# A change to a kernel

A Trainium2 kernel in Tile. Each change is traced through the code before it is run; then its result is given, and at the end why.

## The inputs

From the reference program:

~~~python
D_MODEL = 1024
BATCH = 1
SEQ = 1024
DEPTH = 2
CHUNK = 64
N_META = 16
N_PAD = CHUNK - N_META
N_MIXERS = 2
RMS_EPS = 1e-6
L2_EPS = 1e-6
GDN_QK_HEADS = 8
GDN_V_HEADS = 16
GDN_HEAD_DIM = 128
GDN_CONV = 4
GDN_KEY_DIM = GDN_QK_HEADS * GDN_HEAD_DIM
GDN_VAL_DIM = GDN_V_HEADS * GDN_HEAD_DIM
GDN_QKV_DIM = 2 * GDN_KEY_DIM + GDN_VAL_DIM
GDN_IN = GDN_QKV_DIM + GDN_VAL_DIM + 2 * GDN_V_HEADS
ML_HEADS = 4
ML_QK_DIM = 128
ML_V_DIM = 256
ML_GATE_CAP = 15.0
ML_QK_TOT = ML_HEADS * ML_QK_DIM
ML_V_TOT = ML_HEADS * ML_V_DIM
ML_IN = 2 * ML_QK_TOT + 2 * ML_V_TOT + 2 * ML_HEADS
FFN_DIM = 2816
FFN_CONV = 3
N_GDN_LAYERS = (DEPTH + 1) // 2
N_ML_LAYERS = DEPTH // 2
kernel_name = "hybrid_gdn_mlstm_convffn_trunk"
_drawn_inputs = setup_inputs
def setup_inputs(seed: int = 0) -> dict:
    key = jax.random.key(seed)
    ks = jax.random.split(key, 20)
    f32 = jnp.float32
    nrm = lambda k, shape, s: jax.random.normal(k, shape, f32) * s
    x = nrm(ks[0], (BATCH, SEQ, D_MODEL), 1.0)
    meta_tokens = nrm(ks[1], (N_META, D_MODEL), 1.0)
    norm_w = 1.0 + nrm(ks[2], (DEPTH, 4, D_MODEL), 0.05)
    gdn_w_in = nrm(ks[3], (N_GDN_LAYERS, D_MODEL, GDN_IN), D_MODEL ** -0.5)
    gdn_conv_w = nrm(ks[4], (N_GDN_LAYERS, GDN_CONV, GDN_QKV_DIM), GDN_CONV ** -0.5)
    gdn_a_log = jnp.log(jax.random.uniform(ks[5], (N_GDN_LAYERS, GDN_V_HEADS), f32, 1.0, 16.0))
    dt = jnp.exp(jax.random.uniform(ks[6], (N_GDN_LAYERS, GDN_V_HEADS), f32, np.log(1e-3), np.log(1e-1)))
    gdn_dt_bias = dt + jnp.log(-jnp.expm1(-dt))
    gdn_norm_w = 1.0 + nrm(ks[7], (N_GDN_LAYERS, GDN_HEAD_DIM), 0.05)
    gdn_w_out = nrm(ks[8], (N_GDN_LAYERS, GDN_VAL_DIM, D_MODEL), GDN_VAL_DIM ** -0.5)
    ml_w_in = nrm(ks[9], (N_ML_LAYERS, D_MODEL, ML_IN), D_MODEL ** -0.5)
    ig_b = nrm(ks[10], (N_ML_LAYERS, ML_HEADS), 0.1)
    fg_b = jnp.linspace(3.0, 6.0, ML_HEADS, dtype=f32)[None] + nrm(ks[11], (N_ML_LAYERS, ML_HEADS), 0.1)
    ml_gate_b = jnp.concatenate([ig_b, fg_b], -1)
    ml_norm_w = 1.0 + nrm(ks[12], (N_ML_LAYERS, ML_V_TOT), 0.05)
    ml_w_out = nrm(ks[13], (N_ML_LAYERS, ML_V_TOT, D_MODEL), ML_V_TOT ** -0.5)
    ffn_w_up = nrm(ks[14], (DEPTH, D_MODEL, 2 * FFN_DIM), D_MODEL ** -0.5)
    ffn_conv_w = nrm(ks[15], (DEPTH, FFN_CONV, 2 * FFN_DIM), FFN_CONV ** -0.5)
    ffn_conv_b = nrm(ks[16], (DEPTH, 2 * FFN_DIM), 0.01)
    ffn_w_down = nrm(ks[17], (DEPTH, FFN_DIM, D_MODEL), FFN_DIM ** -0.5)
    return {"x": x, "meta_tokens": meta_tokens, "norm_w": norm_w,
            "gdn_w_in": gdn_w_in, "gdn_conv_w": gdn_conv_w, "gdn_a_log": gdn_a_log,
            "gdn_dt_bias": gdn_dt_bias, "gdn_norm_w": gdn_norm_w, "gdn_w_out": gdn_w_out,
            "ml_w_in": ml_w_in, "ml_gate_b": ml_gate_b, "ml_norm_w": ml_norm_w, "ml_w_out": ml_w_out,
            "ffn_w_up": ffn_w_up, "ffn_conv_w": ffn_conv_w, "ffn_conv_b": ffn_conv_b, "ffn_w_down": ffn_w_down}
def setup_inputs(seed=0):
    import zlib
    import numpy as np
    out = dict(_drawn_inputs(seed))
    spreads = {}
    factors = {'ffn_conv_b': 4.202}
    for name, (base, spread) in spreads.items():
        noise = np.random.default_rng([zlib.crc32(name.encode()), seed]).standard_normal(out[name].shape)
        drawn = base * np.exp(spread * noise) if base else spread * noise
        out[name] = __import__('jax').numpy.asarray(drawn.astype(out[name].dtype))
    for name, factor in factors.items():
        out[name] = (out[name] * factor).astype(out[name].dtype)
    return out
~~~

## The kernel

This version passes the check below. Parts that the changes do not touch are left out, as marked.

~~~python
from itertools import islice
import numpy as np
import concourse.bass as bass
import concourse.tile as tile
from concourse import mybir
from concourse.masks import make_identity
F32 = mybir.dt.float32
F32R = mybir.dt.float32r
F16 = mybir.dt.float16
AF = mybir.ActivationFunctionType
ALU = mybir.AluOpType
PSUM = bass.MemoryType.PSUM
DRAM = bass.MemoryType.DRAM
P = 128
D = 1024
KD = D // P
SEQ = 1024
NMETA = 16
NTOK = NMETA + SEQ
BS = 348
NB = 3
TP = NB * BS
CH = 116
NC_B = BS // CH
NCH = TP // CH
NQK = 8
NV = 16
GDN_COLS = 6176
GDN_T = 48
ML_H = 4
ML_T = 24
FFN = 2816
NF = FFN // P
EPS = 1e-6
LEVELS = (2, 4, 8, 16, 32, 64)
def weave(*parts):
    live = [[g, max(n, 1), 0] for g, n in parts]
    while live:
        p = min(live, key=lambda p: (p[2] + 0.5) / p[1])
        try:
            next(p[0])
            p[2] += 1
        except StopIteration:
            live.remove(p)
def run(g):
    for _ in g:
        pass
class Trunk:
    def __init__(self, tc, a):
        self.tc, self.nc, self.a = tc, tc.nc, a
    def page(self, tag, name, bufs, dt=F32):
        return self.pool.tile([P, BS], dt, tag=tag, name=name, bufs=bufs)
    def split_weights(self, src, name, km=None, cols=P):
        nc = self.nc
        n = km[0] * km[1] if km else KD
        hi = self.pw.tile([P, KD, P], F32R, tag="whi", name=f"whi_{name}")[:, :, :cols]
        lo = self.pw.tile([P, KD, P], F32R, tag="wlo", name=f"wlo_{name}")[:, :, :cols]
        half = n // 2
        for i in range(2):
            sl = slice(i * half, (i + 1) * half)
            raw = self.pw.tile([P, KD // 2, P], F32, tag="raw", name=f"raw_{name}_{i}", bufs=2)[:, :half, :cols]
            if km:
                kh = km[0] // 2
                nc.sync.dma_start(raw.rearrange("p (k m) c -> p k m c", k=kh), src[:, i * kh : (i + 1) * kh])
            else:
                nc.sync.dma_start(raw, src[:, sl])
            nc.scalar.copy(hi[:, sl], raw)
            nc.gpsimd.tensor_tensor(lo[:, sl], raw, hi[:, sl].bitcast(F32), ALU.subtract)
        return hi, lo
    def split_act(self, src, hi, lo, lo_engine=None):
        nc = self.nc
        nc.scalar.copy(hi, src)
        (lo_engine or nc.vector).tensor_tensor(lo, src, hi.bitcast(F32), ALU.subtract)
    def mm3(self, out, w, x, k0, start, stop):
        nc = self.nc
        nc.tensor.matmul(out, w[0], x[0], start=start, stop=False)
        nc.tensor.matmul(out, w[0], x[1], start=False, stop=False)
        nc.tensor.matmul(out, w[1], x[0], start=False, stop=stop)
    def project(self, w, b, name, rows=P):
        ps = self.ps.tile([P, 512], F32, tag="pj", name=f"pj_{name}_{b}", bufs=2)
        for k in range(KD):
            self.mm3(ps[:rows, :BS], (w[0][:, k, :], w[1][:, k, :]), self.x[b][k], k, k == 0, k == KD - 1)
        return ps[:rows, :BS]
    def rstd(self, ps, scale, eps, name, tag="rs", bufs=2):
        nc = self.nc
        t = self.page(tag, f"rs_{name}", bufs)
        nc.scalar.activation(t, ps, AF.Ln, bias=self.const(eps), scale=scale)
        nc.scalar.activation(t, t, AF.Exp, scale=-0.5)
        return t
    def const(self, v):
        return self.consts[v]
    def scratch(self, name):
        return self.page("ast", name, 3)
    def feature_sum(self, pages, name):
        nc = self.nc
        ps = self.ps.tile([P, 512], F32, tag="sp", name=f"fs_{name}", bufs=2)
        for m in range(0, len(pages), 2):
            sq = [self.scratch(f"sq_{name}_{m + i}") for i in range(2)]
            for i in range(2):
                nc.scalar.activation(sq[i], pages[m + i], AF.Square)
            nc.gpsimd.tensor_tensor(sq[0], sq[0], sq[1], ALU.add)
            nc.tensor.matmul(ps[:, :BS], self.ones, sq[0], start=m == 0, stop=m + 2 == len(pages))
        return ps[:, :BS]
    def pre_norm(self, hs, b, row, name):
        nc = self.nc
        out = []
        for m in range(KD):
            hi = self.page("A", f"xh_{name}_{b}_{m}", 48, F32R)
            lo = self.page("A", f"xl_{name}_{b}_{m}", 48, F32R)
            w = self.nw[:, row, m : m + 1]
            nc.scalar.activation(hi, hs[m], AF.Copy, scale=w)
            nc.vector.scalar_tensor_tensor(lo, hs[m], w, hi.bitcast(F32), ALU.mult, ALU.subtract)
            out.append((hi, lo))
        return out, self.rstd(self.feature_sum(hs, f"{name}{b}"), 1.0 / D, EPS, f"{name}{b}", "rx", 3)
    def boundary(self, mix, b, post, pre, name):
        nc = self.nc
        hs = []
        for m in range(KD):
            h = self.fp.tile([P, BS], F32, tag="hs", name=f"hs_{name}_{b}_{m}", bufs=KD)
            nc.sync.dma_start(h, self.hs_src[b][m])
            hs.append(h)
        r = self.rstd(self.feature_sum(mix, f"o{name}{b}"), 1.0 / D, EPS, f"o{name}{b}")
        last = pre is None
        new_src = []
        for m in range(KD):
            nc.vector.scalar_tensor_tensor(mix[m], mix[m], self.nw[:, post, m : m + 1], r, ALU.mult, ALU.mult)
            (nc.vector if m % 2 else nc.gpsimd).tensor_tensor(hs[m], hs[m], mix[m], ALU.add)
            if last:
                t0 = max(NMETA - b * BS, 0)
                t1 = min(NTOK - b * BS, BS)
                o0 = b * BS + t0 - NMETA
                nc.sync.dma_start(self.a["out"][m * P : (m + 1) * P, o0 : o0 + t1 - t0], hs[m][:, t0:t1])
            else:
                d = self.pd.tile([P, BS], F32, tag=f"hs_{name}_{b}_{m}", name=f"hsd_{name}_{b}_{m}", bufs=1)
                nc.sync.dma_start(d, hs[m])
                new_src.append(d)
        if last:
            return None
        self.new_src.append(new_src)
        return self.pre_norm(hs, b, pre, name)
    def out_group(self, g, ks, last, w, inputs, acc, name, post, pre, tag):
        nc = self.nc
        n = len(ks)
        def slab(mp):
            t = self.split_weights(
                w[ks[0] : ks[0] + n, :, 2 * mp : 2 * mp + 2, :].rearrange("k p m c -> p k m c"), f"{name}{g}_{mp}", (n, 2)
            )
            return t
        def unit(b, m, t):
            ps = self.ps.tile([P, 512], F32, tag="pj", name=f"op_{name}_{g}_{b}_{m}", bufs=2)
            for i, k in enumerate(ks):
                self.mm3(ps[:, :BS], (t[0][:, 2 * i + m % 2, :], t[1][:, 2 * i + m % 2, :]), inputs(k, b), i, i == 0, i == n - 1)
            if g == 0:
                acc[b][m] = self.page(tag, f"acc_{name}_{b}_{m}", self.bufs[tag])
                nc.vector.tensor_copy(acc[b][m], ps[:, :BS])
            else:
                with self.tc.high_priority(3000 if last else 0):
                    nc.vector.tensor_tensor(acc[b][m], acc[b][m], ps[:, :BS], ALU.add)
        slabs = [slab(mp) for mp in range(KD // 2)]
        if last:
            self.new_src, nxt = [], []
            ins = nc.scalar.preload_act_table_set("natural_log_exp_and_others")
            self.order(ins, self.last_act)
        for b in range(NB):
            for m in range(KD):
                unit(b, m, slabs[m // 2])
                yield
            if last:
                nxt.append(self.boundary(acc[b], b, post, pre, name))
        if last:
            self.hs_src = self.new_src
            self.x, self.r = zip(*nxt) if pre is not None else (None, None)
    def gate_rows(self, w, b, name):
        row = self.core.tile([P, BS], F32, tag="e", name=f"grow_{name}_{b}", bufs=3)[:32]
        self.nc.vector.tensor_tensor(row, self.project(w, b, f"g{name}", rows=32), self.r[b][:32], ALU.mult)
        return row
    def gates_columns(self, rows, name):
        nc = self.nc
        cols = self.core.tile([CH, BS], F32, tag="att", name=f"gcol_{name}", bufs=4)[:, : NCH * 32]
        pt = self.ps.tile([P, 512], F32, tag="sp", name=f"gt_{name}", bufs=2)
        for c in range(NCH):
            row = rows[c // NC_B][:, c % NC_B * CH : (c % NC_B + 1) * CH]
            nc.tensor.transpose(pt[:CH, c * 32 : (c + 1) * 32], row, self.ident[:32, :32])
        nc.vector.tensor_copy(cols, pt[:CH, : NCH * 32])
        return cols.rearrange("p (c g) -> p c g", g=32)
    def pair(self, n, name, tag="att"):
        t = self.core.tile([CH, BS], F32, tag=tag, name=name, bufs=4)
        return t[:, :n], t[:, n : 2 * n]
    def log1p_exp_neg_abs(self, x, u, z, z2, p):
        nc = self.nc
        nc.scalar.activation(u, x, AF.Abs)
        nc.scalar.activation(u, u, AF.Exp, scale=-1.0)
        nc.vector.tensor_scalar(z, u, 2.0, None, ALU.add)
        nc.vector.reciprocal(z, z)
# ... lines 195 to 202 left out
    def decay_tables(self, g, li, n, name):
        nc = self.nc
        w = n * NCH
        mk = lambda s, p=CH: self.tp.tile([p, n, NCH], F32, tag=f"dt_{s}", name=f"dt_{s}_{name}", bufs=1)
        f = lambda t: t.rearrange("p h c -> p (h c)")
        pg = self.ps.tile([P, 512], F32, tag="sp", name=f"cum_{name}", bufs=2)
        nc.tensor.matmul(pg[:CH, :w], self.tri, g, start=True, stop=True)
        G, s1, nE, kt, gt = mk("G"), mk("s1"), mk("nE"), mk("kt"), mk("gt", P)
        nc.vector.tensor_copy(f(G), pg[:CH, :w])
        pl = self.ps.tile([P, 512], F32, tag="sp", name=f"tot_{name}", bufs=2)
        nc.tensor.matmul(pl[:, :w], self.ones[:CH, :], g, start=True, stop=True)
        nc.scalar.activation(f(gt), pl[:, :w], AF.Exp)
        nc.vector.tensor_tensor(f(s1), li, f(G), ALU.subtract)
        nc.vector.tensor_tensor(f(kt), pl[:CH, :w], f(s1), ALU.add)
        nc.scalar.activation(f(kt), f(kt), AF.Exp)
# ... lines 218 to 220 left out
    def decay_block(self, tb, li, h, b, name, rows_bias=None):
        nc = self.nc
        pr = self.ps.tile([P, 512], F32, tag="sp", name=f"row_{name}", bufs=2)
# ... lines 224 to 226 left out
        eG = self.core.tile([P, BS], F32, tag="e", name=f"eG_{name}", bufs=3)
        nc.scalar.activation(eG, pr[:, :BS], AF.Exp)
        E = self.core.tile([CH, BS], F32, tag="e", name=f"E_{name}", bufs=3)
# ... lines 230 to 235 left out
    def score_block(self, lhs, rhs, mask, name):
        nc = self.nc
        ps = self.ps.tile([P, 512], F32, tag="sp", name=f"sc_{name}", bufs=2)
        for c in range(NC_B):
            sl = slice(c * CH, (c + 1) * CH)
            nc.tensor.matmul(ps[:CH, sl], lhs[:, sl], rhs[:, sl], start=True, stop=True)
        out = self.core.tile([CH, BS], F32, tag=f"sc_{name[:2]}", name=f"scs_{name}", bufs=1)
        v = lambda t: t.rearrange("p (c i) -> p c i", c=NC_B)
        nc.vector.tensor_tensor(v(out), v(ps[:CH, :BS]), mask.unsqueeze(1).broadcast_to([CH, NC_B, CH]), ALU.mult)
        return out
    def gdn_gates(self, rows):
        nc = self.nc
        cols = self.gates_columns(rows, "gdn")
        w = NV * NCH
        hc = lambda t: t.rearrange("p (h c) -> p h c", c=NCH)
        swap = lambda lo: cols[:, :, lo : lo + NV].rearrange("p c h -> p h c")
        bx, ax = self.pair(w, "gd_x")
        u, z = self.pair(w, "gd_u")
        z2, p = self.pair(w, "gd_p")
        g, _ = self.pair(w, "gd_g", "qd")
        lb = self.tp.tile([CH, NV, NCH], F32, tag="lb", name="gd_lb", bufs=1)
# ... lines 257 to 259 left out
        lbf = lb.rearrange("p h c -> p (h c)")
        nc.vector.scalar_tensor_tensor(lbf, bx, 0.0, p, ALU.min, ALU.subtract)
        self.log1p_exp_neg_abs(ax, u, z, z2, p)
        nc.vector.scalar_tensor_tensor(g, ax, 0.0, p, ALU.max, ALU.add)
        nc.vector.tensor_tensor(hc(g), hc(g), self.nea.unsqueeze(2).broadcast_to([CH, NV, NCH]), ALU.mult)
        return lb, self.decay_tables(g, lbf, NV, "gdn")
    def gdn(self):
# ... lines 267 to 271 left out
        tiles = lambda h: [h, NQK + h, 2 * NQK + 2 * h, 2 * NQK + 2 * h + 1, 32 + 2 * h, 32 + 2 * h + 1]
        def project(n):
            h, part = divmod(n, NB)
            if part < 2:
                if h + 1 < NQK:
                    t = tiles(h + 1)
                    yield from self.gdn_project(h + 1, t[2 * part : 2 * part + 2], 2 * part)
                    if part == 1:
                        self.burst([y for i in range(4) for y in self.pages_of[h + 1, i]], self.last, AF.Silu)
            elif h + 1 < NQK:
                yield from self.gdn_project(h + 1, tiles(h + 1)[4:], 4)
                self.burst([y for i in (4, 5) for y in self.pages_of[h + 1, i]], self.last, AF.Silu)
        wg = self.split_weights(a["gdn_gate_w"], "gdn_gates", None, 32)
        t0 = tiles(0)
        ws = [self.split_weights(a["gdn_w_in"][t], f"gi{t}") for t in t0[:3]]
        rows = []
        for b in range(NB):
            rows.append(self.gate_rows(wg, b, "gdn"))
            for i in range(3):
                self.gdn_unit(0, i, t0[i], ws[i], b)
        lb, tb = self.gdn_gates(rows)
        run(self.gdn_project(0, t0[3:4], 3))
        self.burst([y for i in range(4) for y in self.pages_of[0, i]], self.last, AF.Silu)
        def first():
            yield from self.gdn_project(0, tiles(0)[4:], 4)
            self.burst([y for i in (4, 5) for y in self.pages_of[0, i]], self.last, AF.Silu)
        weave((self.gdn_prepare(0, tb, lb), 13), (first(), 6))
        out = self.gdn_out([0, 1, 2])
        for n in range(n_all):
            parts = [(self.gdn_recur(n, tb), 15)]
            if n + 1 < n_all:
                parts.insert(0, (self.gdn_prepare(n + 1, tb, lb), 13))
            if n:
                parts.append((self.gdn_finish(n - 1), 2))
            parts.append((project(n), 6) if n < n_all - NB else (islice(out, 16), 16))
            weave(*parts)
        weave((self.gdn_finish(n_all - 1), 2), (out, 24))
    def conv(self, pool, ps, y, taps, bias, key, b, name, bufs):
        nc = self.nc
        K = taps.shape[1]
        u = pool.tile([P, K - 1 + BS], F32, tag="u", name=f"u_{name}", bufs=bufs)
        nc.vector.tensor_tensor(u[:, K - 1 :], ps, self.r[b], ALU.mult)
        old = self.tails.pop(key, None)
        if old is None:
            nc.gpsimd.memset(u[:, : K - 1], 0.0)
        else:
            nc.gpsimd.tensor_copy(u[:, : K - 1], old)
        if b < NB - 1:
            tail = pool.tile([P, K - 1], F32, tag="tail", name=f"tail_{name}", bufs=6)
            nc.gpsimd.tensor_copy(tail, u[:, BS:])
            self.tails[key] = tail
        nc.scalar.activation(y, u[:, K - 1 :], AF.Identity, scale=taps[:, K - 1 : K], bias=0.0 if bias is None else bias)
        for j in range(K - 2, -1, -1):
            ins = nc.vector.scalar_tensor_tensor(y, u[:, j : j + BS], taps[:, j : j + 1], y, ALU.mult, ALU.add)
        return ins
    def gdn_unit(self, h, i, t, w, b):
        nc = self.nc
        ps = self.project(w, b, f"gi{t}")
        y = self.page("C", f"gy_{t}_{b}", self.c_pages)
        self.pages_of.setdefault((h, i), []).append(y)
        if i >= 4:
            self.last = nc.vector.tensor_tensor(y, ps, self.r[b], ALU.mult)
        else:
            self.last = self.conv(self.core, ps, y, self.cw[:, t, :], None, t, b, f"g{t}_{b}", 2)
    def gdn_project(self, h, tiles, i0):
        for i, t in enumerate(tiles):
            w = self.split_weights(self.a["gdn_w_in"][t], f"gi{t}")
            for b in range(NB):
                self.gdn_unit(h, i0 + i, t, w, b)
                yield
    def burst(self, pages, after, func):
        tc, nc = self.tc, self.nc
        with tc.high_priority(100000):
            prev = after
            for y in pages:
                ins = nc.scalar.activation(y, y, func)
                self.order(ins, prev)
                prev = ins
            self.last_act = nc.scalar.preload_act_table_set("natural_log_exp_and_others")
            self.order(self.last_act, prev)
    def order(self, later, earlier):
        self.tc.add_manual_dep(
            later.ins,
            earlier.ins.name,
            mybir.DependencyInfo(mybir.DependencyClass.NoSync, mybir.DependencyReason.DATA),
            reason="issue order",
        )
    def gdn_prepare(self, n, tb, lb):
# ... lines 360 to 362 left out
        nm = f"{h}_{b}"
        ksq = self.scratch(f"ksq_{nm}")
        nc.scalar.activation(ksq, k, AF.Square)
        ps = self.ps.tile([P, 512], F32, tag="sp", name=f"kn_{nm}", bufs=2)
        nc.tensor.matmul(ps[:, :BS], self.ones, ksq, start=True, stop=True)
        rk = self.rstd(ps[:, :BS], 1.0, EPS, f"k{nm}")
        nc.vector.tensor_tensor(k, k, rk, ALU.mult)
        yield
# ... lines 371 to 374 left out
        at, qd, invs = [], [], []
        XT = [None, None]
        for i in range(2):
            vh = 2 * h + i
            E, eG = self.decay_block(tb, lb, vh, b, f"{vh}_{b}")
            invs.append(self.inverse(kk, E, f"{vh}_{b}", i, XT))
            next(invs[i])
            att = core.tile([CH, BS], F32, tag="att", name=f"att_{vh}_{b}", bufs=4)
            nc.gpsimd.tensor_tensor(att, qk, E, ALU.mult)
            at.append(att)
            qe = core.tile([P, BS], F32, tag="qd", name=f"qd_{vh}_{b}", bufs=4)
            nc.gpsimd.tensor_tensor(qe, q, eG, ALU.mult)
            qd.append(qe)
            yield
        while invs:
# ... lines 390 to 394 left out
    def gdn_recur(self, n, tb):
# ... lines 396 to 398 left out
        at, qd, XT = self.blocks[n]
# ... lines 400 to 403 left out
        def turn(c):
            cc = b * NC_B + c
            sl = slice(c * CH, (c + 1) * CH)
            kts[c] = core.tile([CH, 2, P], F32, tag="ktb", name=f"ktb_{nm}_{c}", bufs=2)
            vts[c] = core.tile([CH, 2, P], F32, tag="vt", name=f"vt_{nm}_{c}", bufs=2)
            pt = self.ps.tile([P, 512], F32, tag="sp", name=f"tr_{nm}_{c}", bufs=2)
            for i, t in enumerate((k, v0, v1)):
                nc.tensor.transpose(pt[:CH, i * P : (i + 1) * P], t[:, sl], self.ident)
            nc.scalar.copy(vts[c], pt[:CH, P : 3 * P].rearrange("p (i d) -> p i d", i=2))
            nc.vector.tensor_tensor(
                kts[c],
                pt[:CH, :P].unsqueeze(1).broadcast_to([CH, 2, P]),
                tb["kt"][:, 2 * h : 2 * h + 2, cc : cc + 1].broadcast_to([CH, 2, P]),
                ALU.mult,
            )
        o = core.tile([P, 2, BS], F32, tag="o", name=f"o_{nm}", bufs=2)
        def outputs(c, S, wv):
            sl = slice(c * CH, (c + 1) * CH)
            po = self.ps.tile([P, 512], F32, tag="sp", name=f"oc_{nm}_{c}", bufs=2)
            for i in range(2):
                os = po[:, i * CH : (i + 1) * CH]
                if S is not None:
                    nc.tensor.matmul(os, S[:, i, :], qd[i][:, sl], start=True, stop=False)
                nc.tensor.matmul(os, wv[:, i, :], at[i][:, sl], start=S is None, stop=True)
            nc.scalar.copy(o[:, :, sl], po[:, : 2 * CH].rearrange("p (i t) -> p i t", i=2))
        waiting = None
        turn(0); turn(1)
        yield
        for c in range(NC_B):
            S = self.S
            cc = b * NC_B + c
            sl = slice(c * CH, (c + 1) * CH)
            cn = f"{nm}_{c}"
            if S is None:
                r = [vts[c][:, i, :] for i in range(2)]
            else:
                ps = self.ps.tile([P, 512], F32, tag="sp", name=f"ks_{cn}", bufs=2)
                nc.tensor.matmul(ps[:CH, : 2 * P], k[:, sl], S.rearrange("p i d -> p (i d)"), start=True, stop=True)
                r = []
                for i in range(2):
                    rt = core.tile([CH, P], F32, tag=f"r{i}", name=f"r{i}_{cn}", bufs=1)
                    nc.vector.scalar_tensor_tensor(
                        rt, ps[:CH, i * P : (i + 1) * P], tb["nE"][:, 2 * h + i, cc : cc + 1], vts[c][:, i, :], ALU.mult, ALU.add
                    )
                    r.append(rt)
                yield
            pw = self.ps.tile([P, 512], F32, tag="sp", name=f"w_{cn}", bufs=2)
            for i in range(2):
                nc.tensor.matmul(pw[:CH, i * P : (i + 1) * P], XT[i][:, sl], r[i], start=True, stop=True)
            wv = core.tile([CH, 2, P], F32, tag="wv", name=f"wv_{cn}", bufs=2)
            nc.vector.tensor_copy(wv.rearrange("p i d -> p (i d)"), pw[:CH, : 2 * P])
            if c + 2 < NC_B:
                turn(c + 2)
            yield
            if cc < NCH - 1:
                pn = self.ps.tile([P, 512], F32, tag="sp", name=f"S_{cn}", bufs=2)
                for i in range(2):
                    nc.tensor.matmul(pn[:, i * P : (i + 1) * P], kts[c][:, i, :], wv[:, i, :], start=True, stop=True)
                Sn = core.tile([P, 2, P], F32, tag="S", name=f"St_{cn}", bufs=2)
                if S is None:
                    nc.vector.tensor_copy(Sn.rearrange("p i d -> p (i d)"), pn[:, : 2 * P])
                else:
                    for i in range(2):
                        nc.vector.scalar_tensor_tensor(
                            Sn[:, i, :], S[:, i, :], tb["gt"][:, 2 * h + i, cc : cc + 1], pn[:, i * P : (i + 1) * P], ALU.mult, ALU.add
# ... lines 469 to 477 left out
        qsq = core.tile([P, BS], F32, tag="qsq", name=f"qsq_{nm}", bufs=1)
        nc.scalar.activation(qsq, q, AF.Square, scale=float(np.sqrt(P * EPS * P)))
        self.blocks[n] = (o, qsq)
    def gdn_finish(self, n):
        h, b = divmod(n, NB)
        o, qsq = self.blocks.pop(n)
        for i in range(2):
            vh = 2 * h + i
            z = self.pages_of[h, 4 + i][b]
            self.finish_head([o[:, i, :]], [z], [self.gnw], qsq, vh, b, 1.28e-10, f"{vh}_{b}")
            yield
    def finish_head(self, os, zs, ws, extra, k0, b, eps, name):
# ... lines 490 to 492 left out
        for i, o in enumerate(os):
            sq = self.scratch(f"osq_{name}_{i}")
            nc.scalar.activation(sq, o, AF.Square)
            if acc is not None:
                nc.gpsimd.tensor_tensor(sq, sq, acc, ALU.add)
            acc = sq
        ps = self.ps.tile([P, 512], F32, tag="sp", name=f"on_{name}", bufs=2)
        nc.tensor.matmul(ps[:, :BS], self.ones, acc, start=True, stop=True)
        r = self.rstd(ps[:, :BS], 1.0 / (n * P), eps, f"on{name}")
        for i, o in enumerate(os):
            nc.vector.scalar_tensor_tensor(o, o, ws[i], r, ALU.mult, ALU.mult)
            y = self.scratch(f"gy_{name}_{i}")
            nc.gpsimd.tensor_tensor(y, o, zs[i], ALU.mult)
            d = self.pd.tile([P, BS], F32, tag=f"o_{self.sub}_{k0 + i}_{b}", name=f"od_{self.sub}_{k0 + i}_{b}", bufs=1)
            nc.sync.dma_start(d, y)
            self.o_src[k0 + i, b] = d
    def inverse(self, kk, E, name, par, out):
# ... lines 510 to 512 left out
        half = lambda tag, n, dt=F16: core.tile([CH, NC_B, CH], dt, tag=tag, name=f"{tag}_{name}", bufs=n)
# ... lines 514 to 516 left out
        A = core.tile([CH, BS], F32, tag="e", name=f"A_{name}", bufs=3)
        nc.gpsimd.tensor_tensor(A, kk, E, ALU.mult)
        nc.gpsimd.tensor_tensor(al, v3(A), ah, ALU.subtract)
        yield
        I, Ib = self.i16, self.i16.unsqueeze(1).broadcast_to([CH, NC_B, CH])
        X, Z = half("X", 2), half("Z", 2)
        bank = lambda tag, n: self.ps.tile([P, 512], F32, tag=tag, name=f"{tag}_{name}_{n}", bufs=2)[:CH]
# ... lines 524 to 573 left out
        R = half("l0", 2)
# ... lines 575 to 580 left out
        XT = core.tile([CH, BS], F32, tag="XT", name=f"XT_{name}", bufs=4)
        nc.scalar.copy(XT, pf[:, :BS])
        out[par] = XT
    def ml_gates(self, rows):
        nc = self.nc
        cols = self.gates_columns(rows, "ml")
        w = ML_H * NCH
        hc = lambda t: t.rearrange("p (h c) -> p h c", c=NCH)
        li = self.tp.tile([CH, ML_H, NCH], F32, tag="li", name="mg_li", bufs=1)
# ... lines 590 to 592 left out
        p, _ = self.pair(w, "mg_p")
        for t, lo in ((lif, 0), (lf, ML_H)):
            src = cols[:, :, lo : lo + ML_H].rearrange("p c h -> p h c")
            nc.vector.tensor_tensor(hc(t), src, self.mgb[:, lo : lo + ML_H].unsqueeze(2).broadcast_to([CH, ML_H, NCH]), ALU.add)
            nc.scalar.activation(t, t, AF.Tanh, scale=1.0 / 15.0)
            nc.vector.tensor_scalar(t, t, 15.0, None, ALU.mult)
        self.log1p_exp_neg_abs(lf, u, z, z2, p)
        nc.vector.scalar_tensor_tensor(lf, lf, 0.0, p, ALU.min, ALU.subtract)
        return li, self.decay_tables(lf, lif, ML_H, "ml")
    def mlstm(self):
# ... lines 603 to 606 left out
        tiles = lambda h: [h, ML_H + h, 8 + 2 * h, 9 + 2 * h, 16 + 2 * h, 17 + 2 * h]
        def project(n):
            h, part = divmod(n, NB)
            if h + 1 < ML_H:
                yield from self.ml_project(h + 1, tiles(h + 1)[2 * part : 2 * part + 2], 2 * part)
                if part == 2:
                    self.burst([y for i in (4, 5) for y in self.pages_of[h + 1, i]], self.last, AF.Sigmoid)
        def first():
            yield from self.ml_project(0, t0[4:], 4)
            self.burst([y for i in (4, 5) for y in self.pages_of[0, i]], self.last, AF.Sigmoid)
        wg = self.split_weights(a["ml_gate_w"], "ml_gates", None, 32)
        t0 = tiles(0)
        ws = [self.split_weights(a["ml_w_in"][t], f"mi{t}") for t in t0[:3]]
        rows = []
        for b in range(NB):
            rows.append(self.gate_rows(wg, b, "ml"))
            for i in range(3):
                self.ml_unit(0, i, t0[i], ws[i], b)
        li, tb = self.ml_gates(rows)
        run(self.ml_project(0, t0[3:4], 3))
        n_all = ML_H * NB
        weave((self.ml_prepare(0, tb, li), 4), (first(), 6))
        out = self.ml_out([0])
        for n in range(n_all):
            parts = [(self.ml_recur(n, tb), 9), (project(n), 6) if n < n_all - NB else (islice(out, 8), 8)]
            if n + 1 < n_all:
                parts.insert(0, (self.ml_prepare(n + 1, tb, li), 4))
            if n:
                parts.append((self.ml_finish(n - 1), 1))
            weave(*parts)
        weave((self.ml_finish(n_all - 1), 1), (out, 1))
    def ml_unit(self, h, i, t, w, b):
        nc = self.nc
        ps = self.project(w, b, f"mi{t}")
        y = self.page("C", f"my_{t}_{b}", self.c_pages)
        self.pages_of.setdefault((h, i), []).append(y)
        if i == 0:
            self.last = nc.vector.scalar_tensor_tensor(y, ps, float(P) ** -0.5, self.r[b], ALU.mult, ALU.mult)
        else:
            self.last = nc.vector.tensor_tensor(y, ps, self.r[b], ALU.mult)
    def ml_project(self, h, tiles, i0):
        for i, t in enumerate(tiles):
            w = self.split_weights(self.a["ml_w_in"][t], f"mi{t}")
            for b in range(NB):
                self.ml_unit(h, i0 + i, t, w, b)
                yield
    def ml_prepare(self, n, tb, li):
        nc, core = self.nc, self.core
        h, b = divmod(n, NB)
        q, k = self.pages_of[h, 0][b], self.pages_of[h, 1][b]
        nm = f"{h}_{b}"
        qk = self.score_block(k, q, self.m_incl, f"mq{nm}")
        yield
        E, eG = self.decay_block(tb, li, h, b, f"m{nm}")
        at = core.tile([CH, BS], F32, tag="att", name=f"matt_{nm}", bufs=4)
        nc.gpsimd.tensor_tensor(at, qk, E, ALU.mult)
        qd = core.tile([P, BS], F32, tag="qd", name=f"mqd_{nm}", bufs=4)
        nc.gpsimd.tensor_tensor(qd, q, eG, ALU.mult)
        yield
        self.blocks[n] = (at, qd)
    def ml_recur(self, n, tb):
# ... lines 668 to 670 left out
        at, qd = self.blocks[n]
# ... lines 672 to 674 left out
        ktb = core.tile([CH, NC_B, P], F32, tag="ktb", name=f"mktb_{nm}", bufs=2)
        vt = core.tile([CH, NC_B, 3, P], F32, tag="vt", name=f"mvt_{nm}", bufs=2)
        nc.gpsimd.memset(vt[:, :, 2, :], 1.0)
        for c in range(NC_B):
            cc = b * NC_B + c
            sl = slice(c * CH, (c + 1) * CH)
            pt = self.ps.tile([P, 512], F32, tag="px", name=f"mtr_{nm}_{c}", bufs=2)
            for i, t in enumerate((k, v0, v1)):
                nc.tensor.transpose(pt[:CH, i * P : (i + 1) * P], t[:, sl], self.ident)
            nc.scalar.copy(vt[:, c, :2, :], pt[:CH, P : 3 * P].rearrange("p (i d) -> p i d", i=2))
            nc.vector.tensor_scalar(ktb[:, c, :], pt[:CH, :P], tb["kt"][:, h, cc : cc + 1], None, ALU.mult)
            yield
        o = core.tile([P, 3, BS], F32, tag="o", name=f"mo_{nm}", bufs=2)
        fl = lambda t: t.rearrange("p i d -> p (i d)")
        for c in range(NC_B):
            S = self.S
# ... lines 691 to 693 left out
            po = self.ps.tile([P, 512], F32, tag="pp", name=f"moc_{cn}", bufs=2)
            for i in range(3):
                os = po[:, i * CH : (i + 1) * CH]
                if S is not None:
                    nc.tensor.matmul(os, S[:, i, :], qd[:, sl], start=True, stop=False)
                nc.tensor.matmul(os, vt[:, c, i, :], at[:, sl], start=S is None, stop=True)
            nc.scalar.copy(o[:, :, sl], po[:, : 3 * CH].rearrange("p (i t) -> p i t", i=3))
            yield
            if cc < NCH - 1:
                pn = self.ps.tile([P, 512], F32, tag="pp", name=f"mS_{cn}", bufs=2)
                nc.tensor.matmul(pn[:, : 3 * P], ktb[:, c, :], fl(vt[:, c, :, :]), start=True, stop=True)
                Sn = core.tile([P, 3, P], F32, tag="S", name=f"mSt_{cn}", bufs=2)
                if S is None:
                    nc.vector.tensor_copy(fl(Sn), pn[:, : 3 * P])
                else:
                    nc.vector.scalar_tensor_tensor(fl(Sn), fl(S), tb["gt"][:, h, cc : cc + 1], pn[:, : 3 * P], ALU.mult, ALU.add)
                self.S = Sn
# ... lines 711 to 726 left out
    def gdn_out(self, groups):
        return self.mixer_out(groups, NV, self.a["gdn_w_out"], "go", 1, 2)
    def ml_out(self, groups):
        return self.mixer_out(groups, 2 * ML_H, self.a["ml_w_out"], "mo", 5, 6)
    def mixer_out(self, groups, nk, w_out, name, post, pre):
        nc = self.nc
        if groups[0] == 0:
# ... lines 734 to 746 left out
    def ffn(self, L, post, pre):
# ... lines 748 to 750 left out
        def unit(j, half, w, b):
            t = half * NF + j
            ps = self.project(w, b, f"fu{L}_{t}")
            y = self.fp.tile([P, BS], F32, tag="fy", name=f"fy_{L}_{t}_{b}", bufs=5)
# ... lines 755 to 764 left out
        weights = lambda j, half: self.split_weights(a["ffn_w_up"][L, half * NF + j], f"fu{L}_{half * NF + j}")
# ... lines 766 to 781 left out
        for g, ks in enumerate(groups):
            make(ks)
            run(self.out_group(g, ks, g == len(groups) - 1, a["ffn_w_down"][L], lambda k, b: mids[k, b], acc, f"f{L}", post, pre, "C"))
    def ffn_constants(self, L):
        self.fcw = self.fp.tile([P, 2 * NF, 3], F32, name=f"fcw_{L}")
        self.fcb = self.fp.tile([P, 2 * NF], F32, name=f"fcb_{L}")
        self.nc.sync.dma_start(self.fcw, self.a["ffn_conv_w"][:, L])
        self.nc.sync.dma_start(self.fcb, self.a["ffn_conv_b"][:, L])
    def page_m(self, name, dt=F32):
        return self.fp.tile([P, BS], dt, tag="M", name=name, bufs=25)
    def run(self, ctx):
        tc, nc, a = self.tc, self.nc, self.a
        self.c_pages = 24
        self.bufs = dict(A=48, C=self.c_pages)
        self.pool = ctx.enter_context(tc.tile_pool(name="pages", bufs=1))
        self.pw = ctx.enter_context(tc.tile_pool(name="weights", bufs=4))
        self.pc = ctx.enter_context(tc.tile_pool(name="constants", bufs=1))
        self.pd = ctx.enter_context(tc.tile_pool(name="spill", bufs=1, space=DRAM))
        self.ps = ctx.enter_context(tc.tile_pool(name="psum", bufs=1, space=PSUM))
        pc = self.pc
        ld = lambda n, shape, dt=F32: self._load(n, shape, dt)
        self.ident = pc.tile([P, P], F32, name="ident")
        make_identity(nc, self.ident)
        self.ones = pc.tile([P, P], F32, name="ones")
        nc.vector.memset(self.ones, 1.0)
        self.i16 = pc.tile([CH, CH], F16, name="i16")
        nc.vector.tensor_copy(self.i16, self.ident[:CH, :CH])
        self.tri = ld("tri", [CH, CH])
        self.m_incl = ld("tri", [CH, CH], name="m_incl") if False else self.tri
        self.m_strict = ld("m_strict", [CH, CH])
        self.m0 = ld("m0", [CH, CH], F16)
        mw = a["mlev"].shape[1]
        ml = ld("mlev", [CH, mw], F16)
        self.mlev, o = [], 0
        for s in LEVELS:
            n = {2: 58, 4: 56, 8: 56, 16: 64, 32: 64, 64: 64}[s]
            self.mlev.append(ml[:, o : o + n])
            o += n
        self.nw = ld("norm_w", [P, 8, KD])
# ... lines 821 to 828 left out
        self.consts = {}
        vals = (EPS, 1.28e-10)
        ct = pc.tile([P, len(vals)], F32, name="cvals")
        for i, v in enumerate(vals):
            nc.vector.memset(ct[:, i : i + 1], v)
            self.consts[v] = ct[:, i : i + 1]
        self.hs_src = [[a["hs0"][b, m] for m in range(KD)] for b in range(NB)]
        def phase(name, bufs=1):
            return tc.tile_pool(name=name, bufs=bufs, reuse_waits="tile")
        first = []
        self.tails = {}
        for b in range(NB):
            hs = []
            for m in range(KD):
                h = self.page("C", f"hs_in_{b}_{m}", self.c_pages)
                nc.sync.dma_start(h, self.hs_src[b][m])
                hs.append(h)
            first.append(self.pre_norm(hs, b, 0, "in"))
        self.x, self.r = zip(*first)
        with phase("gdn_tables") as self.tp, phase("gdn_core") as self.core:
            self.plev = []
            for s in LEVELS:
                t = self.core.tile([CH, NC_B, CH], F16, tag=f"pl{s}", name=f"pl{s}", bufs=1)
                nc.gpsimd.memset(t, 0.0)
                self.plev.append(t)
            self.sub = "g"
            self.gdn()
        with phase("ffn0") as self.fp:
            self.ffn_constants(0)
            run(self.gdn_out([3]))
# ... lines 859 to 866 left out
    def _load(self, n, shape, dt=F32, name=None):
        t = self.pc.tile(shape, dt, name=name or f"c_{n}")
        self.nc.sync.dma_start(t, self.a[n])
        return t
def constants():
# ... lines 872 to 879 left out
    for s in LEVELS:
        rows = np.arange(CH)[:, None]
        n = {2: 58, 4: 56, 8: 56, 16: 64, 32: 64, 64: 64}[s]
        cols = np.arange(CH + 64)
        cols = cols[(cols // s) % 2 == 0][:n][None, :]
        parts.append(((rows // (2 * s) == cols // (2 * s)) & ((rows // s) % 2 == 1)).astype(np.float16))
    c["mlev"] = np.concatenate(parts, 1)
    return c
def arrange(x, meta_tokens, norm_w, gdn_w_in, gdn_conv_w, gdn_a_log, gdn_dt_bias, gdn_norm_w, gdn_w_out, ml_w_in, ml_gate_b, ml_norm_w, ml_w_out, ffn_w_up, ffn_conv_w, ffn_conv_b, ffn_w_down):
    f = lambda t: np.ascontiguousarray(t)
    hs = np.concatenate([meta_tokens, x[0], np.zeros((TP - NTOK, D), x.dtype)], 0)
    o = {}
    o["hs0"] = f(hs.reshape(NB, BS, KD, P).transpose(0, 2, 3, 1))
    cols = lambda w, n: f(w[:, : n * P].reshape(KD, P, n, P).transpose(2, 1, 0, 3))
    rows = lambda w: f(w.reshape(-1, P, KD, P))
    pad32 = lambda w: f(np.concatenate([w, np.zeros((D, 32 - w.shape[1]), w.dtype)], 1).reshape(KD, P, 32).transpose(1, 0, 2))
    o["gdn_w_in"] = cols(gdn_w_in[0], GDN_T)
    o["gdn_gate_w"] = pad32(gdn_w_in[0][:, GDN_T * P :])
    o["gdn_w_out"] = rows(gdn_w_out[0])
    o["ml_w_in"] = cols(ml_w_in[0], ML_T)
    o["ml_gate_w"] = pad32(ml_w_in[0][:, ML_T * P :])
    o["ml_w_out"] = rows(ml_w_out[0])
    o["ffn_w_up"] = np.stack([cols(ffn_w_up[l], 2 * NF) for l in range(2)])
    o["ffn_w_down"] = np.stack([rows(ffn_w_down[l]) for l in range(2)])
    o["norm_w"] = f(norm_w.reshape(8, KD, P).transpose(2, 0, 1))
    o["gdn_conv_w"] = f(gdn_conv_w[0].reshape(4, 32, P).transpose(2, 1, 0))
# ... lines 906 to 914 left out
def build(nc, arrays):
    from contextlib import ExitStack
    a = {}
    for n, v in arrays.items():
        a[n] = nc.dram_tensor(f"in_{n}_dram", v.shape, mybir.dt.from_np(v.dtype), kind="ExternalInput").ap()
    a["out"] = nc.dram_tensor("out_0_dram", (D, SEQ), F32, kind="ExternalOutput").ap()
    with tile.TileContext(nc) as tc, ExitStack() as ctx:
        Trunk(tc, a).run(ctx)
def kernel(**inputs):
    import concourse.bacc as bacc
    from concourse.bass_utils import run_bass_kernel_spmd
    nc = bacc.Bacc("TRN2", target_bir_lowering=False, num_devices=1)
    arrays = arrange(**{n: np.asarray(v) for n, v in inputs.items()})
    build(nc, arrays)
    r = run_bass_kernel_spmd(nc, [{f"in_{n}_dram": v for n, v in arrays.items()}], core_ids=[0])
    out = r.results[0]["out_0_dram"]
    return np.ascontiguousarray(out.T)[None]
~~~

## The check

Each version is built for the chip and then run in the instruction-level simulator with its race detector on. The run must end, and the outputs must be finite and agree with the reference within bounds. A version can fail by a data race, a semaphore race, a deadlock, NaN or inf, wrong values, a read of memory that it has not written, or a refusal by the build. The simulator fills memory that was never written with NaN and refuses most reads of bytes that still belong to an earlier tile. Tile gives a tile its slot at its first write; tiles of one tag take their slots in the order in which the code first writes them, while other ready work may be reordered; a deadlock over slots is found when the kernel is built. The race detector takes semaphore waits and drains, with what follows from them, as order. Queue order serves between TensorE's matmuls and transposes, except in the row-tile case below; on another engine it does not order a compute instruction's write after an earlier compute instruction's read, whatever the distance. It also counts as data races, when nothing orders them, two engines on one PSUM bank and 32-partition quadrant, reads included; two matmuls from different row tiles of one tiling mode into one bank and quadrant; and two Pool instructions in which different Q7 cores both read or both write the same 16 partitions, the cores being counted from each operand's start partition. A wait on an engine's compute instruction covers its earlier compute instructions. Most reads of SBUF or PSUM bytes last written under another tensor's name are refused, padding included.

## Change 1, to the kernel above

~~~diff
--- before.py
+++ after.py
@@ -101,17 +101,30 @@
             nc.gpsimd.tensor_tensor(sq[0], sq[0], sq[1], ALU.add)
             nc.tensor.matmul(ps[:, :BS], self.ones, sq[0], start=m == 0, stop=m + 2 == len(pages))
         return ps[:, :BS]
-    def pre_norm(self, hs, b, row, name):
-        nc = self.nc
+    def pre_norm(self, hs, b, row, name, late):
+        nc = self.nc
+        r = None if late else self.rstd(self.feature_sum(hs, f"{name}{b}"), 1.0 / D, EPS, f"{name}{b}")
         out = []
         for m in range(KD):
             hi = self.page("A", f"xh_{name}_{b}_{m}", 48, F32R)
             lo = self.page("A", f"xl_{name}_{b}_{m}", 48, F32R)
             w = self.nw[:, row, m : m + 1]
-            nc.scalar.activation(hi, hs[m], AF.Copy, scale=w)
-            nc.vector.scalar_tensor_tensor(lo, hs[m], w, hi.bitcast(F32), ALU.mult, ALU.subtract)
+            if late:
+                nc.scalar.activation(hi, hs[m], AF.Copy, scale=w)
+                nc.vector.scalar_tensor_tensor(lo, hs[m], w, hi.bitcast(F32), ALU.mult, ALU.subtract)
+            else:
+                y = self.scratch(f"xs_{name}_{b}_{m}")
+                nc.vector.scalar_tensor_tensor(y, hs[m], w, r, ALU.mult, ALU.mult)
+                self.split_act(y, hi, lo, nc.gpsimd if m % 3 == 2 else nc.vector)
             out.append((hi, lo))
-        return out, self.rstd(self.feature_sum(hs, f"{name}{b}"), 1.0 / D, EPS, f"{name}{b}", "rx", 3)
+        if late:
+            r = self.rstd(self.feature_sum(hs, f"{name}{b}"), 1.0 / D, EPS, f"{name}{b}", "rx", 3)
+        return out, r
+    def take(self, out, ps, b):
+        r = self.r[b]
+        if r is None:
+            return self.nc.scalar.copy(out, ps)
+        return self.nc.vector.tensor_tensor(out, ps, r[: out.shape[0]], ALU.mult)
     def boundary(self, mix, b, post, pre, name):
         nc = self.nc
         hs = []
@@ -137,7 +150,7 @@
         if last:
             return None
         self.new_src.append(new_src)
-        return self.pre_norm(hs, b, pre, name)
+        return self.pre_norm(hs, b, pre, name, True)
     def out_group(self, g, ks, last, w, inputs, acc, name, post, pre, tag):
         nc = self.nc
         n = len(ks)
@@ -172,7 +185,7 @@
             self.x, self.r = zip(*nxt) if pre is not None else (None, None)
     def gate_rows(self, w, b, name):
         row = self.core.tile([P, BS], F32, tag="e", name=f"grow_{name}_{b}", bufs=3)[:32]
-        self.nc.vector.tensor_tensor(row, self.project(w, b, f"g{name}", rows=32), self.r[b][:32], ALU.mult)
+        self.take(row, self.project(w, b, f"g{name}", rows=32), b)
         return row
     def gates_columns(self, rows, name):
         nc = self.nc
@@ -310,7 +323,7 @@
         nc = self.nc
         K = taps.shape[1]
         u = pool.tile([P, K - 1 + BS], F32, tag="u", name=f"u_{name}", bufs=bufs)
-        nc.vector.tensor_tensor(u[:, K - 1 :], ps, self.r[b], ALU.mult)
+        self.take(u[:, K - 1 :], ps, b)
         old = self.tails.pop(key, None)
         if old is None:
             nc.gpsimd.memset(u[:, : K - 1], 0.0)
@@ -320,7 +333,7 @@
             tail = pool.tile([P, K - 1], F32, tag="tail", name=f"tail_{name}", bufs=6)
             nc.gpsimd.tensor_copy(tail, u[:, BS:])
             self.tails[key] = tail
-        nc.scalar.activation(y, u[:, K - 1 :], AF.Identity, scale=taps[:, K - 1 : K], bias=0.0 if bias is None else bias)
+        nc.scalar.activation(y, ps if self.r[b] is None else u[:, K - 1 :], AF.Identity, scale=taps[:, K - 1 : K], bias=0.0 if bias is None else bias)
         for j in range(K - 2, -1, -1):
             ins = nc.vector.scalar_tensor_tensor(y, u[:, j : j + BS], taps[:, j : j + 1], y, ALU.mult, ALU.add)
         return ins
@@ -330,7 +343,7 @@
         y = self.page("C", f"gy_{t}_{b}", self.c_pages)
         self.pages_of.setdefault((h, i), []).append(y)
         if i >= 4:
-            self.last = nc.vector.tensor_tensor(y, ps, self.r[b], ALU.mult)
+            self.last = self.take(y, ps, b)
         else:
             self.last = self.conv(self.core, ps, y, self.cw[:, t, :], None, t, b, f"g{t}_{b}", 2)
     def gdn_project(self, h, tiles, i0):
@@ -643,7 +656,7 @@
         if i == 0:
             self.last = nc.vector.scalar_tensor_tensor(y, ps, float(P) ** -0.5, self.r[b], ALU.mult, ALU.mult)
         else:
-            self.last = nc.vector.tensor_tensor(y, ps, self.r[b], ALU.mult)
+            self.last = self.take(y, ps, b)
     def ml_project(self, h, tiles, i0):
         for i, t in enumerate(tiles):
             w = self.split_weights(self.a["ml_w_in"][t], f"mi{t}")
@@ -843,7 +856,7 @@
                 h = self.page("C", f"hs_in_{b}_{m}", self.c_pages)
                 nc.sync.dma_start(h, self.hs_src[b][m])
                 hs.append(h)
-            first.append(self.pre_norm(hs, b, 0, "in"))
+            first.append(self.pre_norm(hs, b, 0, "in", False))
         self.x, self.r = zip(*first)
         with phase("gdn_tables") as self.tp, phase("gdn_core") as self.core:
             self.plev = []
~~~

### Trace

1. The diff in order.
 - `pre_norm` takes `late`. When it is false, `r` comes from `self.rstd(...)` with the default tag `rs`, `bufs=2`, before the page loop. When it is true, `r` comes afterwards from tag `rx`, 3 slots.
 - The early branch writes a scratch page `xs_...` (tag `ast`, 3 slots), scales by `w` and `r`, and splits into `hi`, `lo` (tag `A`, 48 slots). GpSimd does the subtraction for m = 2 and 5.
 - `return out, r` replaces the direct return.
 - `take` is new: a ScalarE copy if `self.r[b]` is None, else a VectorE multiply.
 - `boundary` passes `True`.
 - `gate_rows`, `conv`, `gdn_unit` (i >= 4) and `ml_unit` (i > 0) call `take`.
 - `conv` selects `ps` or `u` as the source of its ScalarE step.
 - `run` passes `False` for the three input blocks.

2. The late branch. `boundary` calls `pre_norm(hs, b, pre, name, True)`. The Copy with scale, the VectorE subtraction and the `rx` statistic come in the order they had before. `r` is first None and is then overwritten by the `rx` page, so `self.r[b]` is a page for the later sublayers. `take` multiplies by it over `r[: out.shape[0]]`, which is 128 rows, and this is the old product. This hunk closes.

3. Operands of the early branch. `nc.vector.scalar_tensor_tensor(y, hs[m], w, r, ALU.mult, ALU.mult)` reads SBUF `[128, 348]` twice plus a `[128, 1]` scalar and writes SBUF; the partitions all start at 0. `split_act(y, hi, lo, ...)` does `nc.scalar.copy(hi, src)` and then the subtraction from `src` and `hi.bitcast(F32)`. GpSimd touches only SBUF here, so the PSUM ban does not apply. `y` is written before `copy` reads it, and `hi` before the subtraction reads it. These are tile accesses that Tile's tracking connects. Legal and ordered.

4. `take` shapes. In `gate_rows`, `row` is `[:32]` of an `e` page, `project(..., rows=32)` gives `ps[:32, :348]`, and `r[:32]` matches. In `conv` the output is `u[:, K - 1 :]`, 128 rows by 348. In `gdn_unit` and `ml_unit` it is a full page. Only one input is in PSUM. These close as operands.

5. Which value does `self.r[b]` hold in the GDN phase? `first.append(self.pre_norm(hs, b, 0, "in", False))` appends `(out, r)`. With `late` false, `r` was assigned `self.rstd(...)`, which returns `t`, a page. Nothing in the function resets it to None. So `self.x, self.r = zip(*first)` makes `self.r` three `rs` pages. `take` therefore uses the multiply for all of them and never the ScalarE copy.

6. Consequence for values. The activations already carry `r`, from `y = hs * w * r`. `take` multiplies the projection by `r` again, so q, k, v, z and the gates all get r squared where r once is right. `x` is drawn with deviation 1 over 1024 features, so r lies near 1 with a spread of about 1/sqrt(2048), 2.2 percent per token. That is a finite error on each token, separate from any ordering question. The padding rows are zero with r near 1000, and zero stays zero. Whether the check's bounds reject a few percent is not shown, though the three-pass `mm3` splitting suggests a precise target.

7. Slots of `rs`. The pages have the names `rs_in0`, `rs_in1`, `rs_in2`, each first written by the `AF.Ln` activation in `rstd`, in that order. The tag has `bufs=2`. `rs_in0` takes one slot and `rs_in1` the other. `rs_in2` needs one of them released. A release depends on all of a tile's accessors, so the question is how late `self.r[0]` and `self.r[1]` are read.

8. Readers of `rs_in0` and `rs_in1`. `gate_rows` reads `self.r[b]`, and `gdn_unit` reads it through `conv` or `take`, for each tile and block. In `gdn`, after the loop over b, `run(self.gdn_project(0, t0[3:4], 3))` calls `gdn_unit(0, 3, t0[3], w, b)` for b = 0, 1, 2. Its `conv` executes `self.take(u[:, K - 1 :], ps, b)`, which reads `rs_in0` for b = 0 and `rs_in1` for b = 1. Later heads read them as well. Neither page can be released before this point.

9. Could that unit run before `rs_in2` is written, so that the pages get free? Its weights come from `self.split_weights(self.a["gdn_w_in"][t], ...)`, whose `whi` tile is in pool `weights` with `bufs=4`. The earlier `whi` tiles are `whi_gdn_gates` and the three for `t0[:3]`, four in all. The one for `t0[3]` is the fifth, and it needs one of those four released.

10. Readers of the four. `rows.append(self.gate_rows(wg, b, "gdn"))` uses `wg` for b = 0, 1 and 2. `self.gdn_unit(0, i, t0[i], ws[i], b)` uses each of `ws[0]`, `ws[1]`, `ws[2]` for b = 0, 1 and 2. Each has a last matmul in `project` with `self.x[2][k]`. So no `whi` slot gets free until block 2 of the activations exists.

11. Block 2 of the activations. `self.x[2]` is `hi`, `lo` from `split_act(y, ...)`, with `y` written from `hs[m]`, `w` and `r`, where `r` is `rs_in2`. The chain is then:
 - `rs_in2` waits for the release of `rs_in0` or `rs_in1`;
 - both have readers in the `t0[3]` units;
 - those units' matmuls wait for the fifth `whi`;
 - the fifth `whi` waits for `wg` or a `ws[i]`;
 - each of those waits for matmuls on `self.x[2]`;
 - `self.x[2]` waits for `rs_in2`.
 This is a closed cycle.

12. Can reordering or priority break it? Tiles of one tag are first written in code order, so `whi` for `t0[3]` cannot overtake the four before it, and later `rs` pages, such as those of `gdn_prepare`, come after `rs_in2`. `high_priority` changes which ready instruction goes first, and nothing on this chain is ready. The left-out lines at the start of `gdn` do not alter the printed `ws`, `wg` or `self.r` readers. The before-version avoided this with tag `rx` and 3 slots for the three statistics.

13. Remaining pools. `ast` has 3 slots: `sq[0]`, `sq[1]` and one `xs` page at a time fit, since each `xs` page is read at once by its split. `A` needs 3 x 16 = 48 of 48. No new tag is opened, so SBUF does not grow. The PSUM tags are unchanged. The ScalarE read of `ps` in `conv` and the ScalarE form of `take` are never reached, because step 5 gives no None.

14. Weighing. Two faults stand: the returned `r`, which applies the norm twice (step 6), and the three long-lived `rs` pages over two slots (steps 7 to 11). The first shows only if the kernel finishes. The second comes while slots are assigned, on every schedule, and depends on no numeric bound. The forecast is a deadlock over the `rs` slots, found when the kernel is built.

Verdict before the run: it deadlocks (chance of passing: 2 in 100).

### Result

The version deadlocked.

~~~text
DeadlockException: Deadlock detected!
Tile raw_gi32_0_1047 (needed by I-1048, InstDMACopy from kernel.py::66) is waiting for a slot of tag 'raw' of pool 'weights' (bufs=2); all of that tag's slots are held by raw_gi17_0_913, raw_gi17_1_917.
Tile whi_gi17_911 (needed by I-915, InstTensorCopy from kernel.py::67) is waiting for a slot of tag 'whi' of pool 'weights' (bufs=4); all of that tag's slots are held by whi_gdn_gates_399, whi_gi0_409, whi_gi16_429, whi_gi8_419.
Tile rs_in2_330 (needed by I-331, InstActivation from kernel.py::87) is waiting for a slot of tag 'rs' of pool 'pages' (bufs=2); all of that tag's slots are held by rs_in0_146, rs_in1_238.
If the tiles on a line above must be live at the same time, raise bufs= for their tag or give some of them another tag.
  line 941, in kernel: build(nc, arrays)
  line 934, in build: with tile.TileContext(nc) as tc, ExitStack() as ctx:
~~~

## Trying a fix

Steps 5 to 11 found this: returning `r` keeps rs_in0_146 and rs_in1_238 live, so rs_in2_330 waits; whi_gi17_911 finds its four slots held, closing the cycle. raw_gi32_0_1047 is downstream. The repair must return None early, which ends those reads and cures step 6's doubled norm.

~~~diff
--- before.py
+++ after.py
@@ -120,5 +120,5 @@
         if late:
             r = self.rstd(self.feature_sum(hs, f"{name}{b}"), 1.0 / D, EPS, f"{name}{b}", "rx", 3)
-        return out, r
+        return out, r if late else None
     def take(self, out, ps, b):
         r = self.r[b]
~~~

Each input `rs` page is now read only by its eight scalings, so `rs_in2` can take a freed slot. `take` and `conv` receive None and apply no second norm. The later sublayers keep their three `rx` pages. The new risk lies in branches never run before: ScalarE reads `ps` twice in `conv`, and `burst` orders itself after a ScalarE copy. Left-out readers of `self.r` are possible but unlikely, and no tag grows. Chance of passing: 90 in 100.

The patched version passed the check.

The run confirms that returning None for the input blocks removes the deadlock and that the values agree with the reference; it was not run on a chip. The patch cures the fault and gives up nothing of the change, whose ScalarE copies now run. One correction: "read only by its eight scalings" leaves out the `AF.Exp` step in `rstd`, which also reads the page. The printed lines show no other place to mend.

## Why change 1 failed

A slot of a tag is free only after its tile's last access, read or write, and the `bufs` of the tag bounds how many tiles can wait for theirs; the code sets that bound and the message names the holders. Before the change, the three statistics that `pre_norm` returned had the tag `rx` with 3 slots, one for each block, so none had to wait for another's late readers.

On a chip. The build stops while the instructions are being ordered, so no program exists and nothing reaches a chip.

The trace in hindsight. Steps 5 and 7 to 11 decided it and hold. Step 2 slips in one detail: it calls `r[: out.shape[0]]` 128 rows, but in `gate_rows` of the mLSTM sublayer the output has 32 rows, as in the old `self.r[b][:32]`. The product is still the old one, and the verdict does not rest on it. The trace did not foresee the `raw` line, which is a consequence of the stalled `whi` tile and not a separate cause.

Step 12 touched the left-out start of `gdn`, but the verdict rested on printed lines.

Step 6 named a second fault, `r` applied twice in the GDN phase. The build stopped first, so its numerical effect was not run. The patched version does not have it: `self.r[b]` is None there, `take` copies, and `conv` reads `ps`. The forms that step 13 calls never reached are therefore the ones that the patched version runs.

To carry over. When a change makes a helper return a tile that it used to keep local or took from another tag, count how many such tiles stay live until their last reader against that tag's `bufs`, and follow what those readers wait for. Check also that the returned factor is not already folded into the data.
